# A change to a kernel

A Trainium2 kernel in raw Bass. Each change is traced through the code before it is run; then its result is given, and at the end why.

## The inputs

From the reference program:

~~~python
D_MODEL = 1024
BATCH = 1
SEQ = 256
DEPTH = 2
N_MIXERS = 2
EPS = 1e-6
ML_H = 4
ML_DV = 2 * D_MODEL // ML_H
ML_DQK = ML_DV // 2
ML_QK = ML_H * ML_DQK
ML_V = ML_H * ML_DV
ML_PROJ = 2 * ML_QK + 2 * ML_V + 2 * ML_H
ML_CHUNK = 64
CONV_K = 4
DA_DH = 64
DA_DV = 2 * DA_DH
DA_H = D_MODEL // DA_DV
DA_QK = DA_H * 2 * DA_DH
DA_PROJ = 2 * DA_QK + DA_H * DA_DV
DA_EPS = 1e-5
Q_BLOCK = 128
N_GROUPS = 4
EXPERTS_PER_GROUP = 8
N_EXPERTS = N_GROUPS * EXPERTS_PER_GROUP
TOP_K_IN_GROUP = 2
D_EXPERT = D_MODEL // 4
TOK_BLOCK = 128
kernel_name = 'hybrid_mlstm_diffattn_hmoe'
_drawn_inputs = setup_inputs
def setup_inputs(seed: int = 0) -> dict:
    key = jax.random.key(seed)
    ks = jax.random.split(key, 32)
    n_a = (DEPTH + 1) // 2
    n_b = DEPTH // 2
    D = D_MODEL
    def nrm(k, shape, scale):
        return jax.random.normal(k, shape, jnp.float32) * scale
    return {
        'x': nrm(ks[0], (BATCH, SEQ, D), 1.0),
        'norm_mix': 1.0 + nrm(ks[1], (DEPTH, D), 0.01),
        'norm_ffn': 1.0 + nrm(ks[2], (DEPTH, D), 0.01),
        'ml_w_in': nrm(ks[3], (n_a, D, ML_PROJ), D ** -0.5),
        'ml_conv': nrm(ks[4], (n_a, CONV_K, 2 * ML_QK), 0.5),
        'ml_b_i': nrm(ks[5], (n_a, ML_H), 0.1),
        'ml_b_f': jnp.linspace(3.0, 6.0, ML_H)[None, :] + nrm(ks[6], (n_a, ML_H), 0.01),
        'ml_norm': 1.0 + nrm(ks[7], (n_a, ML_V), 0.01),
        'ml_w_out': nrm(ks[8], (n_a, ML_V, D), ML_V ** -0.5),
        'da_w_in': nrm(ks[9], (n_b, D, DA_PROJ), D ** -0.5),
        'da_lq1': nrm(ks[10], (n_b, DA_DH), 0.1),
        'da_lk1': nrm(ks[11], (n_b, DA_DH), 0.1),
        'da_lq2': nrm(ks[12], (n_b, DA_DH), 0.1),
        'da_lk2': nrm(ks[13], (n_b, DA_DH), 0.1),
        'da_norm': 1.0 + nrm(ks[14], (n_b, DA_DV), 0.01),
        'da_w_out': nrm(ks[15], (n_b, DA_H * DA_DV, D), (DA_H * DA_DV) ** -0.5),
        'moe_w_group': nrm(ks[16], (DEPTH, D, N_GROUPS), D ** -0.5),
        'moe_b_group': nrm(ks[17], (DEPTH, N_GROUPS), 0.01),
        'moe_w_expert': nrm(ks[18], (DEPTH, D, N_EXPERTS), D ** -0.5),
        'moe_b_expert': nrm(ks[19], (DEPTH, N_EXPERTS), 0.01),
        'moe_w_gu': nrm(ks[20], (DEPTH, N_EXPERTS, D, 2 * D_EXPERT), D ** -0.5),
        'moe_w_down': nrm(ks[21], (DEPTH, N_EXPERTS, D_EXPERT, D), D_EXPERT ** -0.5),
        'final_norm': 1.0 + nrm(ks[22], (D,), 0.01),
    }
def setup_inputs(seed=0):
    import zlib
    import numpy as np
    out = dict(_drawn_inputs(seed))
    spreads = {}
    factors = {'ml_b_i': 64.0,
     'ml_norm': 12.755,
     'da_lq1': 6.59,
     'da_norm': 31.059,
     'moe_b_group': 26.403,
     'moe_b_expert': 10.792,
     'final_norm': 30.831,
     'norm_ffn': 6.371}
    for name, (base, spread) in spreads.items():
        noise = np.random.default_rng([zlib.crc32(name.encode()), seed]).standard_normal(out[name].shape)
        drawn = base * np.exp(spread * noise) if base else spread * noise
        out[name] = __import__('jax').numpy.asarray(drawn.astype(out[name].dtype))
    for name, factor in factors.items():
        out[name] = (out[name] * factor).astype(out[name].dtype)
    return out
~~~

## The kernel

This version passes the check below. Parts that the changes do not touch are left out, as marked.

~~~python
import math
from contextlib import ExitStack
import concourse.bass as bass
from concourse import mybir
F32 = mybir.dt.float32
F32R = mybir.dt.float32r
BF16 = mybir.dt.bfloat16
I32 = mybir.dt.int32
ALU = mybir.AluOpType
ACT = mybir.ActivationFunctionType
AX_X = mybir.AxisListType.X
P = 128
D = 1024
T = 256
NT = T // P
DC = D // P
EPS = 1e-6
HM = 4
DQK = 256
DV = 512
QC = 2 * HM * DQK // P
# ... lines 22 to 24 left out
HA = 8
# ... lines 26 to 29 left out
EG = 8
E = G * EG
F = D // 4
LOGITS = G + E
BIG = 1e30
LAMBDA_INIT = 0.8 - 0.6 * math.exp(-0.3 * 1)
UNIT = 2048
RING = 12
CH = 512
# ... lines 39 to 47 stand in the diff
W_TOP = 128
XS = NPOS + W_TOP
UE = 3
U_ML_IN = 24
U_ML_OUT = 8
U_MOE = UE * 47
U_DA_IN = 12
U_DA_OUT = 4
U0_ML_OUT = U_ML_IN
U0_MOE0 = U0_ML_OUT + U_ML_OUT
U0_DA_IN = U0_MOE0 + U_MOE
U0_DA_OUT = U0_DA_IN + U_DA_IN
U0_MOE1 = U0_DA_OUT + U_DA_OUT
U_ALL = U0_MOE1 + U_MOE
SPLIT0 = {"ml_in": 0, "ml_out": U_ML_IN}
SPLIT0["da_in"] = U_ML_IN + U_ML_OUT
SPLIT0["da_out"] = SPLIT0["da_in"] + U_DA_IN
# ... lines 65 to 71 left out
C_RANKED = N_KEPT
# ... lines 73 to 75 left out
def ranked_column(wide, base, rank):
    at = C_RANKED
    for w, b, lo, hi in COL_RUNS:
        if (w, b) == (wide, base) and lo <= rank < hi:
            return at + rank - lo
        at += hi - lo
# ... lines 82 to 98 left out
SLOT_COL = []
PARTS = []
LAST_PART = []
for _slot, (_kind, _k) in enumerate(SLOTS):
    if _kind == "kept":
        _own = [(KEPT_W, _k)]
    elif _kind == "over":
# ... lines 106 to 109 left out
    for _n, (_w, _col) in enumerate(_own):
# ... lines 111 to 113 left out
N_PART = len(PARTS)
COLS_MADE = 7 + P // KEPT_W + sum(1 + P // _w for _w, _, _, _ in COL_RUNS) + P // 32
OVER_PART = min(_n for _n, _part in enumerate(PARTS) if _part.col >= C_OVER)
RANK, CNT, CUM, LEFT, FROM, CAP, OVER, OVER_FROM, UNITS, BEFORE = range(1, 11)
C_CONV = 0
C_MLN = TAPS * QC
C_DAN = C_MLN + VC
N_COLS = C_DAN + 1
def program(nc, x, norm_mix, norm_ffn, ml_w_in, ml_conv, ml_b_i, ml_b_f, ml_norm, ml_w_out,
# ... lines 123 to 125 left out
    with ExitStack() as ctx:
# ... lines 127 to 130 left out
        ring = sb("ring", [P, RING, UNIT])
        xres = sb("xres", [P, NT, D])
        xTh = sb("xTh", [P, DC, T], F32R)
        xTl = sb("xTl", [P, DC, T], F32R)
        wh = sb("wh", [P, BUFS, CH], F32R)
        wl = sb("wl", [P, BUFS, CH], F32R)
        big = sb("big", [P, 12 * 1024])
        qkT = big[:, 0:QC * T].rearrange("p (c t) -> p c t", c=QC)
        v_sb = big[:, 4096:8192].rearrange("p (i v) -> p i v", i=NT)
        og = big[:, 8192:12288].rearrange("p (i v) -> p i v", i=NT)
        vA = big[:, 4096:6144].rearrange("p (i v) -> p i v", i=NT)
# ... lines 142 to 144 left out
        pos_row = big[:, 8960:8960 + 2 * T].rearrange("p (k t) -> p k t", k=2)
# ... lines 146 to 156 left out
        lgT = wk[0:LOGITS, 1536:1536 + T]
        gr = wk[0:HM, 0:8 * T].rearrange("h (r t) -> h r t", t=T)
        hitT = sb("hitT", [P, 2, T], F32R)
# ... lines 160 to 174 left out
        conv_u = sb("conv_u", [P, 2, T])
# ... lines 176 to 182 left out
        att_r = sb("att_r", [P, HA, 4])
        ones = sb("ones", [P, P])
        earlier = sb("earlier", [P, P])
# ... lines 186 to 197 left out
        xnh = xTh[:, :, :].rearrange("p c t -> p (c t)").rearrange("p (i d) -> p i d", i=NT)
        xnl = xTl[:, :, :].rearrange("p c t -> p (c t)").rearrange("p (i d) -> p i d", i=NT)
# ... lines 200 to 202 left out
        gT = wk[0:2 * HM, 2048:2048 + T]
# ... lines 204 to 214 left out
        ps = ctx.enter_context(nc.psum_tensor("ps", [P, 8, 512], F32))
        unit_loaded = [sem(f"unit_loaded{i}") for i in range(RING)]
        h_made = sem("h_made")
        l_made = sem("l_made")
        chunk_used = sem("chunk_used")
# ... lines 220 to 248 left out
        xl_ready = sem("xl_ready")
# ... lines 250 to 292 left out
        qk_ready = sem("qk_ready")
        vo_read = sem("vo_read")
# ... lines 295 to 327 left out
        wm_in = ml_w_in[0].rearrange("(p c) n -> p c n", c=DC)
        wd_in = da_w_in[0].rearrange("(p c) n -> p c n", c=DC)
        wm_out = ml_w_out[0].rearrange("(c p) n -> p c n", p=P)
        wd_out = da_w_out[0].rearrange("(c p) n -> p c n", p=P)
        def unit(u):
            return ring[:, u % RING, :]
        def unit_is_there(eng, u):
            eng.wait_ge(unit_loaded[u % RING], 16 * (u // RING + 1))
        block = ctx.enter_context(nc.Block())
        MIX = [("ml_in", 0, U_ML_IN), ("ml_out", U0_ML_OUT, U_ML_OUT), ("da_in", U0_DA_IN, U_DA_IN), ("da_out", U0_DA_OUT, U_DA_OUT)]
        def slot_free(sp, u):
            old = u - RING
            if old < 0:
                return
            for stage, u0, n in MIX:
                if u0 <= old < u0 + n:
                    sp.wait_ge(l_made, 4 * (SPLIT0[stage] + old - u0 + 1))
                    return
            layer = 0 if old < U0_DA_IN else 1
            slot, k = divmod(old - (U0_MOE0, U0_MOE1)[layer], UE)
            sp.wait_ge(gu_mm if k < 2 else y_mm, layer * N_PART + LAST_PART[slot] + 1)
        @block.sync
        def _(sp):
            def load(u, src, shape):
# ... lines 352 to 361 stand in the diff
            def moe(layer):
                gu = moe_w_gu[layer].rearrange("e (p c) f -> e p c f", c=DC)
                dn = moe_w_down[layer].rearrange("e (c p) n -> e p c n", c=2)
                u0 = (U0_MOE0, U0_MOE1)[layer]
                for slot, (kind, k) in enumerate(SLOTS):
                    if kind == "kept":
                        for j in range(UE):
                            src = gu[k, :, 4 * j:4 * j + 4, :] if j < 2 else dn[k, :, :, :]
                            load(u0 + UE * slot + j, src, src.shape[1])
                        continue
# ... lines 372 to 375 left out
                    at = SLOT_COL[slot]
                    e = sp.value_load(expert_of[0:1, at:at + 1], min_val=0, max_val=E - 1)
                    any_left = sp.value_load(used[0:1, at:at + 1], min_val=0, max_val=1)
                    for j in range(UE):
                        u = u0 + UE * slot + j
                        slot_free(sp, u)
                        src = gu[bass.ds(e, 1), :, 4 * j:4 * j + 4, :] if j < 2 else dn[bass.ds(e, 1), :, :, :]
                        sp.dma_start(unit(u).rearrange("p (c n) -> p c n", c=src.shape[2]),
                                     src.rearrange("e p c f -> p (e c) f"), cond=any_left).then_inc(unit_loaded[u % RING], 16)
# ... lines 385 to 387 left out
            sp.dma_start(w_gate[:], wm_in[:, :, U_ML_IN // 2 * 512:]).then_inc(w_gate_loaded, 16)
            load_in(0, wm_in, range(RING // 2))
            sp.dma_start(b_i[:], ml_b_i.rearrange("o h -> h o")).then_inc(consts_loaded, 16)
            sp.dma_start(b_f[:], ml_b_f.rearrange("o h -> h o")).then_inc(consts_loaded, 16)
            sp.dma_start(g_ffn[:], norm_ffn.rearrange("l (p c) -> p l c", c=DC)).then_inc(consts_loaded, 16)
            for layer in range(2):
                sp.dma_start(w_rout[:, layer, :, 0:G], moe_w_group[layer].rearrange("(p c) g -> p c g", c=DC)).then_inc(consts_loaded, 16)
                sp.dma_start(w_rout[:, layer, :, G:], moe_w_expert[layer].rearrange("(p c) g -> p c g", c=DC)).then_inc(consts_loaded, 16)
                for i in range(NT):
                    sp.dma_start(b_rout[:, layer, i, 0:G], moe_b_group[layer:layer + 1, :].to_broadcast([P, G])).then_inc(consts_loaded, 16)
# ... lines 398 to 407 stand in the diff
            sp.dma_start(ring[:, 0, 0:D], final_norm.rearrange("(o d) -> o d", o=1).to_broadcast([P, D])).then_inc(g_fin_loaded, 16)
            for i in range(NT):
                sp.wait_ge(out_ready, i + 1)
                sp.dma_start(out[0, i * P:(i + 1) * P, :], xn[:, i, :]).then_inc(out_stored, 16)
            sp.wait_ge(out_stored, 16 * NT)
        @block.gpsimd
        def _(pool):
            pool.dma_start(par_rows[C_CONV:C_MLN, :], ml_conv[0].rearrange("j (c p) -> (j c) p", p=P)).then_inc(par_loaded, 16)
            pool.dma_start(par_rows[C_MLN:C_DAN, :], ml_norm[0].rearrange("(c p) -> c p", p=P)).then_inc(par_loaded, 16)
# ... lines 417 to 459 left out
            at = 0
            for wide, base, lo, hi in COL_RUNS:
                table(nc.gpsimd.iota(rank_of[:, at:at + hi - lo], [[1, hi - lo]], base=lo, channel_multiplier=0,
                                     allow_small_or_imprecise_dtypes=True))
                for p0 in range(0, P, wide):
                    table(nc.gpsimd.iota(rel[p0:p0 + wide, C_RANKED + at:C_RANKED + at + hi - lo], [[0, hi - lo]], base=base + 1,
                                         channel_multiplier=1, allow_small_or_imprecise_dtypes=True))
                at += hi - lo
# ... lines 468 to 477 left out
        def _(act):
            warmed = [0]
            def warm(func):
                if warmed[0]:
                    act.wait_ge(act_warm, warmed[0])
                nc.scalar.activation(warm_out[:], warm_in[:], func).then_inc(act_warm, 1)
                warmed[0] += 1
            def norm(n):
                if n:
                    warm(ACT.Sqrt)
                for i in range(NT):
# ... lines 489 to 495 left out
                    nc.scalar.activation(st[:, 4 + i:5 + i], st[:, 2 + i:3 + i], ACT.Sqrt).then_inc(root_ready, 1)
            def evac_T(n, g_col):
                for c in range(DC):
                    act.wait_ge(xn_T, 4 * n + c // 2 + 1)
                    nc.scalar.mul(xTh[:, c, :], ps[:, 4 + c // 2, c % 2 * T:(c % 2 + 1) * T], g_col[:, c:c + 1]).then_inc(xh_ready, 1)
            def make_h(ch, c, src):
                if ch >= BUFS:
                    act.wait_ge(chunk_used, ch - (BUFS - 1))
                nc.scalar.copy(wh[:, c % BUFS, :], src).then_inc(h_made, 1)
            def first_h(u0, ch0, n=BUFS):
                unit_is_there(act, u0)
                for c in range(n):
                    make_h(ch0 + c, c, unit(u0)[:, c * CH:(c + 1) * CH])
            def output(u0, ch0, chunks, T0, n, g_cols):
                def pair(b):
                    act.wait_ge(y_T, T0 // 2 + b + 1)
                    for c in (2 * b, 2 * b + 1):
                        nc.scalar.mul(xTh[:, c % DC, :], ps[:, 4 + b % 4, c % 2 * T:(c % 2 + 1) * T], g_cols(c)).then_inc(yh_ready, 1)
                for b in range(4):
                    pair(b)
                for c in range(BUFS, 2 * chunks):
                    if c % 4 == 0:
                        unit_is_there(act, u0 + c // 4)
                    make_h(ch0 + c, c, unit(u0 + c // 4)[:, c % 4 * CH:(c % 4 + 1) * CH])
                    if c % 4 == 3 and c // 4 + 3 < chunks // 2:
                        pair(c // 4 + 3)
            def split_block(u0, ch0, nb, after, there=BUFS):
                for c in range(there if nb == 0 else 0, DC):
                    u = u0 + 2 * nb + c // 4
                    if c % 4 == 0:
                        unit_is_there(act, u)
                    make_h(ch0 + 8 * nb + c, c, unit(u)[:, c % 4 * CH:(c % 4 + 1) * CH])
                    if nb and c in AFTER:
                        after(nb - 1, AFTER.index(c))
            act.wait_ge(warm_ready, 1)
            warm(ACT.Sqrt)
# ... lines 532 to 535 left out
            def ml_after(nb, k):
                c = 4 * nb + k
                if nb < 4:
                    act.wait_ge(chunk_used, 8 * (nb + 1))
                    if c >= 2:
                        act.wait_ge(qk_ready, c - 1)
                    w = par[:, C_CONV + (TAPS - 1) * QC + c:C_CONV + (TAPS - 1) * QC + c + 1]
                    nc.scalar.mul(conv_u[:, c % 2, :], ps[:, c % 8, 0:T], w).then_inc(conv_tap, 1)
                if 0 < c <= QC:
                    act.wait_ge(conv_done, c)
                    nc.scalar.activation(qkT[:, c - 1, :], conv_u[:, (c - 1) % 2, :], ACT.Silu).then_inc(qk_ready, 1)
                if nb >= 4 and k % 2 == 0:
                    b, i = (nb - 4) % 4, k // 2
                    act.wait_ge(chunk_used, 8 * (nb + 1))
                    src = ps[:, (2 * b + i) % 8, :]
                    if nb < 8:
                        nc.scalar.copy(v_sb[:, i, b * DV:(b + 1) * DV], src).then_inc(vo_read, 1)
                    else:
                        nc.scalar.activation(og[:, i, b * DV:(b + 1) * DV], src, ACT.Sigmoid).then_inc(vo_read, 1)
# ... lines 555 to 568 left out
            warm(ACT.Exp)
# ... lines 570 to 576 left out
            first_h(U0_ML_OUT, 4 * SPLIT0["ml_out"])
            warm(ACT.Sqrt)
            for h in range(HM):
# ... lines 580 to 586 left out
                if h == HM - 2:
                    act.wait_ge(hms, 1)
                    nc.scalar.activation(st[:, 16:22], st[:, 8:14], ACT.Sqrt).then_inc(hroot, 1)
            act.wait_ge(hms, 2)
            nc.scalar.activation(st[:, 22:24], st[:, 14:16], ACT.Sqrt).then_inc(hroot, 1)
            output(U0_ML_OUT, 4 * SPLIT0["ml_out"], VC, 0, 0, lambda c: par[:, C_MLN + c:C_MLN + c + 1])
            def experts(layer):
                n0 = layer * N_PART
                def window(n):
# ... lines 596 to 602 left out
                    at = act.value_load(first_at[0:1, part.col:part.col + 1], min_val=0, max_val=XS - part.wide)
                    nc.scalar.copy(xw[:, n % 2, :, 0:part.wide], Xs[:, :, bass.ds(at, part.wide)]).then_inc(xw_ready, 1)
                def y_high(n):
                    part = PARTS[n]
                    act.wait_ge(y_mm, n0 + n + 1)
                    nc.scalar.copy(yh[:, 0:8 * part.wide], ps[:, 7, 0:8 * part.wide]).then_inc(yh_made, 1)
# ... lines 609 to 614 left out
                for n, part in enumerate(PARTS):
# ... lines 616 to 624 left out
            def moe(layer):
# ... lines 626 to 628 left out
                warm(ACT.Exp)
                act.wait_ge(log_mm, layer + 1)
                nc.scalar.copy(lgT, ps[0:LOGITS, 0, 0:T]).then_inc(lgT_ready, 1)
                nc.scalar.copy(xnh, xn).then_inc(xnh_ready, 1)
# ... lines 633 to 636 left out
                act.wait_ge(ediff, layer + 1)
                nc.scalar.activation(st[:, 28:30], st[:, 26:28], ACT.Exp).then_inc(eexp, 1)
                warm(ACT.Silu)
                for c in range(0, DC, 2):
                    act.wait_ge(gath_mm, DC * layer + c + 1)
                    nc.scalar.mul(Xs[:, c, 0:NPOS], ps[:, c, :], g_ffn[:, layer, c:c + 1]).then_inc(xs_act, 1)
                experts(layer)
            moe(0)
            norm(2)
# ... lines 646 to 659 stand in the diff
                if h >= 2:
                    act.wait_ge(aw_T, h - 1)
                for i in range(NT):
                    seg = slice(i * P, (2 * i + 1) * P)
                    for c in range(2):
                        k = 4 * b + 2 * i + c
                        nc.scalar.activation(ew[:, b, c, seg], ps[:, 2 * (1 - b) + c, seg], ACT.Exp,
                                             bias=st[:, 16 + k:17 + k], scale=DH ** -0.5,
                                             accum_out=st[:, 24 + k:25 + k]).then_inc(aex, 1)
            def keep_turned(h):
                act.wait_ge(aw_T, h + 1)
                nc.scalar.copy(awT[h], ps[:, 6, 0:384]).then_inc(awT_ready, 1)
            def head_squares(h):
                act.wait_ge(apv_read, h + 1)
                if h:
                    act.wait_ge(att_sq, h)
                for i in range(NT):
                    sq = nc.scalar.activation(conv_u[:, i, 0:DVA], og[:, i, h * DVA:(h + 1) * DVA], ACT.Square,
                                              accum_out=st[:, 40 + HA * i + h:41 + HA * i + h])
                sq.then_inc(att_sq, 1)
            def values_kept(b, i):
                act.wait_ge(chunk_used, 4 * SPLIT0["da_in"] + 8 * (b + 5))
                nc.scalar.copy(vA[:, i, b * 512:(b + 1) * 512], ps[:, 4 + i, :]).then_inc(vo_read, 1)
            def half_root(half):
# ... lines 684 to 725 stand in the diff
            output(U0_DA_OUT, 4 * SPLIT0["da_out"], HA, VC, 2, lambda c: lam_s[:, 6:7])
            moe(1)
            norm(4)
        @block.vector
        def _(dve):
            steps = [0]
            def done(ins):
                steps[0] += 1
                ins.then_inc(dve_step, 1)
# ... lines 735 to 747 left out
            def evac_T(n, g_col):
                for c in range(DC):
                    if c % 2 == 0:
                        dve.wait_ge(xh_ready, DC * n + c + 2)
                    nc.vector.scalar_tensor_tensor(out=xTl[:, c, :], in0=ps[:, 4 + c // 2, c % 2 * T:(c % 2 + 1) * T],
                                                   scalar=g_col[:, c:c + 1], in1=xTh[:, c, :].bitcast(F32),
                                                   op0=ALU.mult, op1=ALU.subtract).then_inc(xl_ready, 1)
            def make_l(ch, c, src):
                dve.wait_ge(h_made, ch + 1)
                b = c % BUFS
                nc.vector.tensor_tensor(wl[:, b, :], src, wh[:, b, :].bitcast(F32), ALU.subtract).then_inc(l_made, 1)
            def first_l(u0, ch0, n=BUFS):
                for c in range(n):
                    make_l(ch0 + c, c, unit(u0)[:, c * CH:(c + 1) * CH])
            def output(u0, ch0, chunks, T0, n, g_cols):
                def pair(b):
                    dve.wait_ge(yh_ready, T0 + 2 * b + 2)
                    for c in (2 * b, 2 * b + 1):
                        nc.vector.scalar_tensor_tensor(out=xTl[:, c % DC, :], in0=ps[:, 4 + b % 4, c % 2 * T:(c % 2 + 1) * T],
                                                       scalar=g_cols(c), in1=xTh[:, c % DC, :].bitcast(F32),
# ... lines 768 to 770 left out
                for c in range(BUFS, 2 * chunks):
                    make_l(ch0 + c, c, unit(u0 + c // 4)[:, c % 4 * CH:(c % 4 + 1) * CH])
                    if c % 4 == 3 and c // 4 + 3 < chunks // 2:
                        pair(c // 4 + 3)
                residual(n, chunk_used, ch0 + 2 * chunks)
            def split_block(u0, ch0, nb, after, there=BUFS):
                for c in range(there if nb == 0 else 0, DC):
                    make_l(ch0 + 8 * nb + c, c, unit(u0 + 2 * nb + c // 4)[:, c % 4 * CH:(c % 4 + 1) * CH])
                    if nb and c in AFTER:
                        after(nb - 1, AFTER.index(c))
# ... lines 781 to 803 left out
            nc.vector.tensor_copy(gT, ps[0:2 * HM, 7, 0:T]).then_inc(gates_copied, 1)
            def ml_after(nb, k):
# ... lines 806 to 809 left out
                src = ps[:, c % 8, 0:T]
                dve.wait_ge(conv_tap, c + 1)
                for tap in range(TAPS - 2, -1, -1):
                    lag = TAPS - 1 - tap
                    w = par[:, C_CONV + tap * QC + c:C_CONV + tap * QC + c + 1]
                    ins = nc.vector.scalar_tensor_tensor(out=u[:, lag:T], in0=src[:, 0:T - lag], scalar=w,
                                                         in1=u[:, lag:T], op0=ALU.mult, op1=ALU.add)
# ... lines 817 to 820 left out
            for nb in range(12):
# ... lines 822 to 833 left out
                if nb == 6:
                    dve.wait_ge(gates_sel, 1)
                    nc.vector.tensor_scalar(gr[:, 0, :], ps[0:HM, 7, 0:T], b_i[:, 0:1], None, ALU.add).then_inc(gates_read, 1)
                    nc.vector.tensor_scalar(gr[:, 4, :], ps[0:HM, 7, T:2 * T], b_f[:, 0:1], None, ALU.add).then_inc(gates_read, 1)
# ... lines 838 to 854 left out
            for h in range(HM):
                R = ps[:, h // 2, (h % 2) * T:(h % 2 + 1) * T]
                nc.vector.tensor_tensor(wT[:, h, 0:P], R[:, 0:P], neg_ts[:], ALU.add)
                nc.vector.tensor_copy(wT[:, h, P:T], R[:, P:T])
                nc.vector.tensor_tensor(wT[:, h, T:T + P], R[:, P:T], neg_ts[:], ALU.add).then_inc(dm_ready, 1)
            def head_out(h):
# ... lines 861 to 867 left out
                for i in range(NT):
                    sl = og[:, i, h * DV:(h + 1) * DV]
                    dve.wait_ge(vo_read, 8 + 2 * h + i + 1)
# ... lines 871 to 882 left out
            for h in range(HM):
# ... lines 884 to 889 left out
                if h == 1:
                    first_l(U0_ML_OUT, 4 * SPLIT0["ml_out"])
# ... lines 892 to 897 left out
            output(U0_ML_OUT, 4 * SPLIT0["ml_out"], VC, 0, 0, lambda c: par[:, C_MLN + c:C_MLN + c + 1])
            def per(k):
                return per_expert[:, k:k + 1]
            def columns(bank, layer, lo, hi, made, known):
                n, own = hi - lo, slice(lo, hi)
# ... lines 903 to 926 left out
            def experts(layer):
                n0 = layer * N_PART
                def a_turned(n):
# ... lines 930 to 934 left out
                    at = dve.value_load(first_at[0:1, part.col:part.col + 1], min_val=0, max_val=XS - part.wide)
                    dve.wait_ge(a_T, n0 + n + 1)
                    nc.vector.tensor_tensor(aT[:, :, 0:part.wide], ps[:, 6, 0:2 * part.wide].rearrange("p (k s) -> p k s", k=2),
                                            w_row[:, :, bass.ds(at, part.wide)].to_broadcast([P, 2, part.wide]), ALU.mult).then_inc(aT_ready, 1)
# ... lines 939 to 951 left out
                for n, part in enumerate(PARTS):
# ... lines 953 to 969 left out
            def moe(layer):
# ... lines 971 to 980 left out
                def first_max(dst, vals, mx, k, tmp):
# ... lines 982 to 984 left out
                    done(nc.vector.tensor_tensor(dst, tmp, st[:, 22:24].rearrange("p (i o) -> p i o", o=1).to_broadcast([P, NT, k]), ALU.is_equal))
# ... lines 986 to 1026 left out
                kept = slice(0, N_KEPT)
# ... lines 1028 to 1072 left out
            first_l(U0_DA_IN, 4 * SPLIT0["da_in"])
            evac_T(2, g_mix[:, 1, :])
            def maxima(h):
                k = 4 * (h % 2)
                dve.wait_ge(asc_mm, h + 1)
                for i in range(NT):
                    red = nc.vector.tensor_reduce(st[:, 8 + k + 2 * i:10 + k + 2 * i], ps[:, 2 - k // 2:4 - k // 2, i * P:(2 * i + 1) * P], AX_X, ALU.max)
                done(red)
                nc.vector.tensor_scalar(st[:, 16 + k:20 + k], st[:, 8 + k:12 + k], -DH ** -0.5, None, ALU.mult).then_inc(asc_max, 1)
            def combine(h):
                b = h % 2
                dve.wait_ge(aex, 4 * (h + 1))
                done(nc.vector.reciprocal(att_r[:, h, :], st[:, 24 + 4 * b:28 + 4 * b]))
                done(nc.vector.scalar_tensor_tensor(out=st[:, 56:58], in0=st[:, 24 + 4 * b:28 + 4 * b:2], scalar=lam_s[:, 5:6],
                                                    in1=att_r[:, h, 1:4:2], op0=ALU.mult, op1=ALU.mult))
                for i in range(NT):
                    seg = slice(i * P, (2 * i + 1) * P)
                    nc.vector.scalar_tensor_tensor(out=ew[:, b, 0, seg], in0=ew[:, b, 1, seg], scalar=st[:, 56 + i:57 + i], in1=ew[:, b, 0, seg],
                                                   op0=ALU.mult, op1=ALU.add).then_inc(aw_ready, 1)
                dve.wait_ge(aw_ready, 2 * h + 2)
            def head_out_att(h):
                dve.wait_ge(apv, h + 1)
                for i in range(NT):
                    mul = nc.vector.tensor_scalar(og[:, i, h * DVA:(h + 1) * DVA], ps[:, VALUE_BANK[h], i * P:(i + 1) * P],
                                                  att_r[:, h, 2 * i:2 * i + 1], None, ALU.mult)
                mul.then_inc(apv_read, 1)
            def half_squares(half):
                own = st[:, 40:56].rearrange("p (i h) -> p i h", i=NT)[:, :, half * HA // 2:(half + 1) * HA // 2]
                dve.wait_ge(att_sq, HA // 2 * (half + 1))
                nc.vector.tensor_scalar(own, own, 1.0 / DVA, DA_EPS, ALU.mult, ALU.add).then_inc(hms, 1)
            def half_out(half):
                own = st[:, 40:56].rearrange("p (i h) -> p i h", i=NT)[:, :, half * HA // 2:(half + 1) * HA // 2]
                dve.wait_ge(hroot, 3 + half)
                done(nc.vector.reciprocal(own, own))
                for i in range(NT):
# ... lines 1108 to 1137 stand in the diff
            moe(1)
            norm(4)
        @block.tensor
        def _(pe):
            def split_mm(dst, lhs, rhs, start, stop):
                pe.matmul(dst, lhs[0], rhs[0], start=start, stop=False)
                pe.matmul(dst, lhs[1], rhs[0], start=False, stop=False)
                return pe.matmul(dst, lhs[0], rhs[1], start=False, stop=stop)
            def input_T(n):
                if n:
                    pe.wait_ge(res_done, 4 * n)
                for i in range(NT):
                    pe.wait_ge(xn_ready, NT * n + i + 1)
                    for c in range(DC):
                        col = (c % 2) * T + i * P
# ... lines 1153 to 1160 left out
                if n == 0:
                    pe.wait_ge(xl_ready, DC)
            def x_tile(c, i):
                return xTh[:, c, i * P:(i + 1) * P], xTl[:, c, i * P:(i + 1) * P]
            def w_chunk(ch, cols=slice(0, CH)):
                return wh[:, ch % BUFS, cols], wl[:, ch % BUFS, cols]
            def project_T(ch0, nb, n):
                for c in range(DC):
                    if nb == 0:
                        pe.wait_ge(xl_ready, DC * n + c + 1)
                    ch = ch0 + 8 * nb + c
                    pe.wait_ge(l_made, ch + 1)
                    for cc in range(4):
                        mm = split_mm(ps[:, (nb % 2) * 4 + cc, 0:T], w_chunk(ch, slice(cc * P, (cc + 1) * P)),
                                      (xTh[:, c, :], xTl[:, c, :]), c == 0, c == DC - 1)
                    mm.then_inc(chunk_used, 1)
            def project(ch0, nb, bank):
                for c in range(DC):
                    ch = ch0 + 8 * nb + c
                    pe.wait_ge(l_made, ch + 1)
                    for i in range(NT):
                        mm = split_mm(ps[:, bank + i, :], x_tile(c, i), w_chunk(ch), c == 0, c == DC - 1)
                    mm.then_inc(chunk_used, 1)
            def output(ch0, chunks, T0, to_T, before):
                def pair(b):
                    if b >= 4:
                        pe.wait_ge(yl_ready, T0 + 2 * b - 6)
                    for c in (2 * b, 2 * b + 1):
                        before(c)
                        for i in range(NT):
                            mm = to_T(ps[:, 4 + b % 4, c % 2 * T + i * P:c % 2 * T + (i + 1) * P], c, i)
# ... lines 1192 to 1194 left out
                for c in range(chunks):
                    pe.wait_ge(yl_ready, T0 + c + 1)
                    for half in range(2):
                        ch = ch0 + 2 * c + half
                        pe.wait_ge(l_made, ch + 1)
                        for i in range(NT):
                            mm = split_mm(ps[:, 2 * i + half, :], x_tile(c % DC, i), w_chunk(ch), c == 0, c == chunks - 1)
                        mm.then_inc(chunk_used, 1)
# ... lines 1203 to 1207 left out
            for c in range(DC):
                mm = split_mm(ps[:, 7, 0:T], (wg_h[:, c, :], wg_l[:, c, :]), (xTh[:, c, :], xTl[:, c, :]), c == 0, c == DC - 1)
            mm.then_inc(gates_mm, 1)
            def gate_parts():
                pe.wait_ge(vo_read, 12)
                pe.wait_ge(gate_rows, 1)
                pe.wait_ge(gate_emt, 1)
                for i in range(NT):
                    for k, row in enumerate((5, 7)):
                        mm = pe.transpose(ps[:, 3, (2 * i + k) * HM:(2 * i + k + 1) * HM], gr[:, row, i * P:(i + 1) * P], ident[0:HM, 0:HM])
                mm.then_inc(gate_cols_mm, 1)
                for h in range(HM):
                    mm = pe.matmul(ps[:, h // 2, (h % 2) * T:(h % 2 + 1) * T], ident[0:HM, h:h + 1].to_broadcast([HM, P]), gr[:, 1, :], start=True, stop=True)
                mm.then_inc(rows_bcast, 1)
                pe.wait_ge(qk_ready, QC)
            def scores(h):
                if h >= 2:
                    pe.wait_ge(s_ready, h - 1)
                for s in range(2):
                    for c in range(2):
                        q, k = qkT[:, 2 * h + c, s * P:T], qkT[:, QC // 2 + 2 * h + c, s * P:(s + 1) * P]
                        mm = pe.matmul(ps[:, 2 + h % 2, s * T:s * T + T - s * P], k, q, start=(c == 0), stop=(c == 1))
                mm.then_inc(sc_mm, 1)
            for nb in range(12):
                if nb < 4:
# ... lines 1233 to 1236 left out
                    project_T(0, nb, 0)
                    continue
# ... lines 1239 to 1243 left out
                else:
                    pe.wait_ge(vo_read, 2 * (nb - 7))
# ... lines 1246 to 1248 left out
                if nb == 5:
                    pe.wait_ge(conv_done, 16)
                    for g in range(2):
                        mm = pe.matmul(ps[0:HM, 7, g * T:(g + 1) * T], ident[0:2 * HM, g * HM:(g + 1) * HM], gT, start=True, stop=True)
# ... lines 1253 to 1255 left out
            for h in range(HM):
                if h + 1 < HM:
                    scores(h + 1)
                if h < 2:
                    pe.wait_ge(vo_read, 14 + 2 * h)
# ... lines 1261 to 1263 left out
                for i in range(NT):
                    for s in range(i + 1):
                        lhs = sT[:, h % 2, (i + s) * P:(i + s + 1) * P]
                        pe.matmul(ps[:, h % 2, i:i + 1], lhs, ones[:, 0:1], start=(s == 0), stop=(s == i))
                for i in range(NT):
                    for s in range(i + 1):
                        lhs = sT[:, h % 2, (i + s) * P:(i + s + 1) * P]
                        mm = pe.matmul(ps[:, 4 + 2 * (h % 2) + i, :], lhs, v_sb[:, s, h * DV:(h + 1) * DV], start=(s == 0), stop=(s == i))
# ... lines 1272 to 1277 left out
            def ml_to_T(dst, c, i):
                return pe.matmul(dst, og[:, i, c * P:(c + 1) * P], diag[:, c // 4, i, :], start=True, stop=True)
            output(4 * SPLIT0["ml_out"], VC, 0, ml_to_T, ml_before)
            def experts(layer):
                n0, u0 = layer * N_PART, (U0_MOE0, U0_MOE1)[layer]
                opened = set()
                def gate_up(n):
# ... lines 1285 to 1287 left out
                    for c in range(DC):
                        u = u0 + UE * part.slot + c // 4
                        if part.first and c % 4 == 0:
                            unit_is_there(pe, u)
                        cols = unit(u)[:, c % 4 * CH:(c % 4 + 1) * CH]
# ... lines 1293 to 1313 left out
                def put(n):
# ... lines 1315 to 1318 left out
                    for i in range(NT):
                        for y in (yh, yl):
                            for sub in range(w // 32):
                                for r in range(P // w):
                                    q = r * (w // 32) + sub
                                    mm = pe.matmul(ps[:, q, i * 256:(i + 1) * 256], hitT[w * r:w * (r + 1), n % 2, i * P:(i + 1) * P],
                                                   y[w * r:w * (r + 1), sub * 256:(sub + 1) * 256], start=(q not in opened),
                                                   stop=(n == N_PART - 1 and y is yl), tile_position=(w * r, 0), skip_group_check=True)
                                    opened.add(q)
                    mm.then_inc(put_mm, 1)
                def down(n):
                    part = PARTS[n]
                    w = part.wide
                    u = u0 + UE * part.slot + 2
# ... lines 1333 to 1337 left out
                    for k in range(2):
                        for r in range(P // w):
                            cols = unit(u)[:, k * D + r * 8 * w:k * D + (r + 1) * 8 * w]
# ... lines 1341 to 1373 left out
            def moe(layer):
                input_T(2 * layer + 1)
                pe.wait_ge(small_split, 2 + layer)
                for c in range(DC):
                    pe.wait_ge(xl_ready, DC * (2 * layer + 1) + c + 1)
                    mm = split_mm(ps[:, 0, 0:T], (wr_h[:, c, :], wr_l[:, c, :]), (xTh[:, c, :], xTl[:, c, :]), c == 0, c == DC - 1)
# ... lines 1380 to 1406 left out
                pe.wait_ge(xs_act, 4 * layer + 2)
                for k in range(2):
                    for i in range(NT):
                        mm = pe.matmul(ps[:, 2, k * T + i * P:k * T + (i + 1) * P], st[:, 56 + 2 * k + i:57 + 2 * k + i].to_broadcast([P, P]), ident[:],
                                       start=True, stop=True)
                mm.then_inc(pos_mm, 1)
                pe.wait_ge(xs_act, 4 * layer + 4)
                pe.wait_ge(xs_dve, 4 * layer + 4)
                experts(layer)
# ... lines 1416 to 1422 stand in the diff
                    for c in range(2):
                        bank = ps[:, 2 - 2 * (h % 2) + c, :]
                        lo, hi = i * P, (2 * i + 1) * P
                        part = slice(c * DH, (c + 1) * DH)
                        pe.matmul(bank[:, lo:hi], qkT[part, h, i * P:(i + 1) * P], qkT[part, HA + h, 0:(i + 1) * P],
                                  start=True, stop=False, skip_group_check=True)
                        mm = pe.matmul(bank[:, hi - P:hi], ident_b[:], neg_qk[:], start=False, stop=True, skip_group_check=True)
                mm.then_inc(asc_mm, 1)
            def turn_probs(h):
# ... lines 1432 to 1439 stand in the diff
            def values(h):
                pe.wait_ge(awT_ready, h + 1)
                if 0 < h and VALUE_BANK[h] == VALUE_BANK[h - 1]:
                    pe.wait_ge(apv_read, h)
                for i in range(NT):
                    for s in range(i + 1):
# ... lines 1446 to 1457 stand in the diff
                if g in TURN_AT:
# ... lines 1459 to 1478 stand in the diff
                values(h)
            def da_before(c):
                if c % (HA // 2) == 0:
                    pe.wait_ge(y_ready, 2 * HM + (2 if c == 0 else 4))
            output(4 * SPLIT0["da_out"], HA, VC, lambda dst, c, i: pe.transpose(dst, og[:, i, c * P:(c + 1) * P], ident[:]), da_before)
            moe(1)
CONSTS = 16 * (3 + 2 * 6 + 4)
_INS = ['x', 'norm_mix', 'norm_ffn', 'ml_w_in', 'ml_conv', 'ml_b_i', 'ml_b_f', 'ml_norm', 'ml_w_out',
        'da_w_in', 'da_lq1', 'da_lk1', 'da_lq2', 'da_lk2', 'da_norm', 'da_w_out',
        'moe_w_group', 'moe_b_group', 'moe_w_expert', 'moe_b_expert', 'moe_w_gu', 'moe_w_down', 'final_norm']
def kernel(**inputs):
# ... lines 1490 to 1498 left out
    args.append(nc.dram_tensor("out_0_dram", (1, T, D), F32, kind="ExternalOutput").ap())
# ... lines 1500 to 1502 left out
~~~

## The check

Each version is built for the chip and then run in the instruction-level simulator with its race detector on. The run must end, and the outputs must be finite and agree with the reference within bounds. A version can fail by a data race, a semaphore race, a deadlock, NaN or inf, wrong values, a read of memory that it has not written, or a refusal by the build. The simulator fills memory that was never written with NaN and refuses most reads of bytes that still belong to an earlier tile.

## Change 1, to the kernel above

~~~diff
--- before.py
+++ after.py
@@ -39,9 +39,11 @@
 BUFS = 4
 ML_FIRST = 2
 AFTER = (2, 4, 6, 7)
-SCORES_AT = (3, 6, 8, 11, 13, 16, 18, 20)
-TURN_AT = (9, 10, 11, 13, 16, 18, 20, 23)
-VALUES_AT = (17, 19, 21, 22)
+DA_BLOCKS = (0, 2, 1, 3, 4, 5)
+QK_BANK = (4, 6, 4, 4)
+SCORES_AT = (3, 8, 12, 16, 18, 21, 24, 26)
+TURN_AT = (8, 12, 16, 18, 21, 24, 26, 29)
+VALUES_AT = (25, 27, 28, 30)
 VALUE_BANK = (7, 7, 7, 7, 7, 0, 1, 2)
 AHEAD = 3
 NPOS = 2 * T
@@ -352,10 +354,10 @@
                 slot_free(sp, u)
                 dst = unit(u).rearrange("p (c n) -> p c n", c=shape)
                 sp.dma_start(dst, src).then_inc(unit_loaded[u % RING], 16)
-            def load_in(u0, w, blocks):
-                for nb in blocks:
+            def load_in(u0, w, blocks, u_block=0):
+                for n, nb in enumerate(blocks):
                     for k in range(2):
-                        load(u0 + 2 * nb + k, w[:, 4 * k:4 * k + 4, nb * CH:(nb + 1) * CH], 4)
+                        load(u0 + 2 * (u_block + n) + k, w[:, 4 * k:4 * k + 4, nb * CH:(nb + 1) * CH], 4)
             def load_out(u0, w, units):
                 for k in range(units):
                     load(u0 + k, w[:, 2 * k:2 * k + 2, :], 2)
@@ -398,10 +400,10 @@
                     sp.dma_start(b_rout[:, layer, i, G:], moe_b_expert[layer:layer + 1, :].to_broadcast([P, E])).then_inc(consts_loaded, 16)
             for n, src in enumerate((da_lq1, da_lk1, da_lq2, da_lk2)):
                 sp.dma_start(lam_in[:, n, :], src.to_broadcast([P, DH])).then_inc(consts_loaded, 16)
-            load_in(0, wm_in, range(RING // 2, U_ML_IN // 2))
+            load_in(0, wm_in, range(RING // 2, U_ML_IN // 2), RING // 2)
             load_out(U0_ML_OUT, wm_out, U_ML_OUT)
             moe(0)
-            load_in(U0_DA_IN, wd_in, range(U_DA_IN // 2))
+            load_in(U0_DA_IN, wd_in, DA_BLOCKS)
             load_out(U0_DA_OUT, wd_out, U_DA_OUT)
             moe(1)
             sp.wait_ge(res_done, 16)
@@ -646,14 +648,8 @@
             first_h(U0_DA_IN, 4 * SPLIT0["da_in"])
             evac_T(2, g_mix[:, 1, :])
             def da_after(nb, k):
-                if nb < 4:
-                    c = 4 * nb + k
-                    act.wait_ge(chunk_used, 4 * SPLIT0["da_in"] + 8 * (nb + 1))
-                    nc.scalar.copy(qkT[:, c, :], ps[:, c % 8, 0:T]).then_inc(qk_ready, 1)
-                elif k % 2 == 0:
-                    b, i = nb - 4, k // 2
-                    act.wait_ge(chunk_used, 4 * SPLIT0["da_in"] + 8 * (nb + 1))
-                    nc.scalar.copy(vA[:, i, b * 512:(b + 1) * 512], ps[:, 4 * b + i, :]).then_inc(vo_read, 1)
+                act.wait_ge(chunk_used, 4 * SPLIT0["da_in"] + 8 * (nb + 1))
+                nc.scalar.copy(qkT[:, 4 * DA_BLOCKS[nb] + k, :], ps[:, QK_BANK[nb] + k // 2, k % 2 * T:(k % 2 + 1) * T]).then_inc(qk_ready, 1)
             def exps(h):
                 b = h % 2
                 act.wait_ge(asc_max, h + 1)
@@ -684,42 +680,36 @@
                 act.wait_ge(hms, 3 + half)
                 own = st[:, 40:56].rearrange("p (i h) -> p i h", i=NT)[:, :, half * HA // 2:(half + 1) * HA // 2]
                 nc.scalar.activation(own, own, ACT.Sqrt).then_inc(hroot, 1)
-            for nb in range(3):
+            for nb in range(2):
                 split_block(U0_DA_IN, 4 * SPLIT0["da_in"], nb, da_after)
             warm(ACT.Exp)
-            for g in range(24):
-                nb, c = 3 + g // 8, g % 8
+            for g in range(32):
+                nb, c = 2 + g // 8, g % 8
                 u = U0_DA_IN + 2 * nb + c // 4
                 if c % 4 == 0:
                     unit_is_there(act, u)
                 make_h(4 * SPLIT0["da_in"] + 8 * nb + c, c, unit(u)[:, c % 4 * CH:(c % 4 + 1) * CH])
-                if g == 3:
+                at = g - AHEAD
+                if at in (0, 8, 16):
                     for k in range(4):
-                        da_after(2, k)
-                at = g - AHEAD
-                if at == 8:
-                    for k in range(4):
-                        da_after(3, k)
-                if at == 16:
+                        da_after(1 + at // 8, k)
+                if at == 24:
                     for i in range(NT):
                         values_kept(0, i)
-                if at in TURN_AT and TURN_AT.index(at) < HA - 2:
+                if at in TURN_AT:
                     keep_turned(TURN_AT.index(at))
-                if at == 9:
-                    exps(2)
-                elif at in SCORES_AT and at != 8:
+                if at in SCORES_AT:
                     exps(SCORES_AT.index(at))
-                if at in VALUES_AT[:2]:
-                    head_squares(VALUES_AT.index(at))
-            keep_turned(6)
+                if at in SCORES_AT[6:]:
+                    head_squares(SCORES_AT.index(at) - 6)
             head_squares(2)
+            keep_turned(7)
             head_squares(3)
-            keep_turned(7)
-            warm(ACT.Sqrt)
-            half_root(0)
             first_h(U0_DA_OUT, 4 * SPLIT0["da_out"], 3)
             values_kept(1, 0)
             make_h(4 * SPLIT0["da_out"] + 3, 3, unit(U0_DA_OUT)[:, 3 * CH:4 * CH])
+            warm(ACT.Sqrt)
+            half_root(0)
             for h in range(4, HA):
                 head_squares(h)
             half_root(1)
@@ -1108,30 +1098,30 @@
                     o = og[:, i, half * HA // 2 * DVA:(half + 1) * HA // 2 * DVA].rearrange("p (h v) -> p h v", h=HA // 2)
                     r = st[:, 40 + HA * i + half * HA // 2:40 + HA * i + (half + 1) * HA // 2].rearrange("p (h o) -> p h o", o=1)
                     nc.vector.tensor_tensor(o, o, r.to_broadcast([P, HA // 2, DVA]), ALU.mult).then_inc(y_ready, 1)
-            for nb in range(3):
+            for nb in range(2):
                 split_block(U0_DA_IN, 4 * SPLIT0["da_in"], nb, lambda nb, k: None)
-            for g in range(24):
-                nb, c = 3 + g // 8, g % 8
+            for g in range(32):
+                nb, c = 2 + g // 8, g % 8
                 make_l(4 * SPLIT0["da_in"] + 8 * nb + c, c, unit(U0_DA_IN + 2 * nb + c // 4)[:, c % 4 * CH:(c % 4 + 1) * CH])
                 at = g - AHEAD
                 if at in SCORES_AT:
-                    maxima(SCORES_AT.index(at))
-                    if at != 8:
-                        combine(SCORES_AT.index(at))
-                if at == 9:
-                    combine(2)
-                if at in VALUES_AT[:2]:
-                    head_out_att(VALUES_AT.index(at))
+                    h = SCORES_AT.index(at)
+                    maxima(h)
+                    if h >= 6:
+                        head_out_att(h - 6)
+                    combine(h)
             head_out_att(2)
             head_out_att(3)
             half_squares(0)
             first_l(U0_DA_OUT, 4 * SPLIT0["da_out"], 3)
             dve.wait_ge(chunk_used, 4 * SPLIT0["da_in"] + 8 * 6)
             nc.vector.tensor_copy(vA[:, 1, 512:1024], ps[:, 5, :]).then_inc(vo_read, 1)
+            make_l(4 * SPLIT0["da_out"] + 3, 3, unit(U0_DA_OUT)[:, 3 * CH:4 * CH])
+            head_out_att(4)
+            head_out_att(5)
             half_out(0)
-            make_l(4 * SPLIT0["da_out"] + 3, 3, unit(U0_DA_OUT)[:, 3 * CH:4 * CH])
-            for h in range(4, HA):
-                head_out_att(h)
+            head_out_att(6)
+            head_out_att(7)
             half_squares(1)
             half_out(1)
             output(U0_DA_OUT, 4 * SPLIT0["da_out"], HA, VC, 2, lambda c: lam_s[:, 6:7])
@@ -1416,7 +1406,7 @@
             moe(0)
             input_T(2)
             def a_scores(h):
-                pe.wait_ge(qk_ready, QC + max(12, HA + h + 1))
+                pe.wait_ge(qk_ready, QC + 8 + 8 * (h // 4))
                 if h >= 2:
                     pe.wait_ge(aex, 4 * (h - 1))
                 for i in range(NT):
@@ -1432,8 +1422,6 @@
                 pe.wait_ge(aw_ready, 2 * h + 2)
                 if h:
                     pe.wait_ge(awT_ready, h)
-                else:
-                    pe.wait_ge(qk_ready, QC + 15)
                 for n in range(3):
                     mm = pe.transpose(ps[:, 6, n * P:(n + 1) * P], ew[:, h % 2, 0, n * P:(n + 1) * P], ident[:])
                 mm.then_inc(aw_T, 1)
@@ -1446,12 +1434,23 @@
                         mm = pe.matmul(ps[:, VALUE_BANK[h], i * P:(i + 1) * P], awT[h][:, (i + s) * P:(i + s + 1) * P],
                                        vA[:, s, h * DVA:(h + 1) * DVA], start=(s == 0), stop=(s == i))
                 mm.then_inc(apv, 1)
-            for nb in range(3):
-                if nb == 2:
-                    pe.wait_ge(qk_ready, QC + 4)
-                project_T(4 * SPLIT0["da_in"], nb, 2)
-            for g in range(24):
-                nb, c = 3 + g // 8, g % 8
+            def project_half_banks(nb, c):
+                ch = 4 * SPLIT0["da_in"] + 8 * nb + c
+                if nb == 0:
+                    pe.wait_ge(xl_ready, DC * 2 + c + 1)
+                pe.wait_ge(l_made, ch + 1)
+                for cc in range(4):
+                    dst = ps[:, QK_BANK[nb] + cc // 2, cc % 2 * T:(cc % 2 + 1) * T]
+                    lhs = w_chunk(ch, slice(cc * P, (cc + 1) * P))
+                    pe.matmul(dst, lhs[0], xTh[:, c, :], start=(c == 0 and cc % 2 == 0), stop=False, skip_group_check=True)
+                    pe.matmul(dst, lhs[1], xTh[:, c, :], start=False, stop=False, skip_group_check=True)
+                    mm = pe.matmul(dst, lhs[0], xTl[:, c, :], start=False, stop=(c == DC - 1), skip_group_check=True)
+                mm.then_inc(chunk_used, 1)
+            for nb in range(2):
+                for c in range(DC):
+                    project_half_banks(nb, c)
+            for g in range(32):
+                nb, c = 2 + g // 8, g % 8
                 ch = 4 * SPLIT0["da_in"] + 8 * nb + c
                 if g in SCORES_AT:
                     a_scores(SCORES_AT.index(g))
@@ -1459,20 +1458,16 @@
                     turn_probs(TURN_AT.index(g))
                 if g in VALUES_AT:
                     values(VALUES_AT.index(g))
-                if g == 0:
-                    pe.wait_ge(qk_ready, QC + 8)
-                if g == 8:
-                    pe.wait_ge(qk_ready, QC + 14)
-                if g == 16:
+                if g in (0, 8, 16):
+                    pe.wait_ge(qk_ready, QC + (4, 12, 16)[g // 8])
+                if g == 24:
                     pe.wait_ge(vo_read, 18)
+                if g < 16:
+                    project_half_banks(nb, c)
+                    continue
                 pe.wait_ge(l_made, ch + 1)
-                if g < 8:
-                    for cc in range(4):
-                        mm = split_mm(ps[:, 4 + cc, 0:T], w_chunk(ch, slice(cc * P, (cc + 1) * P)),
-                                      (xTh[:, c, :], xTl[:, c, :]), c == 0, c == DC - 1)
-                else:
-                    for i in range(NT):
-                        mm = split_mm(ps[:, 4 + i, :], x_tile(c, i), w_chunk(ch), c == 0, c == DC - 1)
+                for i in range(NT):
+                    mm = split_mm(ps[:, 4 + i, :], x_tile(c, i), w_chunk(ch), c == 0, c == DC - 1)
                 mm.then_inc(chunk_used, 1)
             pe.wait_ge(vo_read, 20)
             for h in range(4, HA):
~~~

### Trace

1. Hunks in order:
   - Constants: DA_BLOCKS, QK_BANK=(4,6,4,4) and new SCORES_AT, TURN_AT, VALUES_AT.
   - `load_in`: numbers units by position, fetches weight columns by block.
   - SP calls: ML second half passes `RING // 2`; DA uses DA_BLOCKS.
   - ACT `da_after`: reads halves of banks QK_BANK[nb] and the next one, writes qkT, increments qk_ready.
   - ACT schedule: two split blocks, then 32 steps; tail reordered.
   - DVE schedule: same 32 steps; `maxima`, `head_out_att`, `combine` regrouped; tail reordered.
   - PE `a_scores`: wait becomes QC+8 or QC+16. `turn_probs` loses the wait on QC+15.
   - PE `project_half_banks`: replaces `project_T` for DA, two 256-column halves per bank, with waits on xl_ready and l_made.
   - PE loop: waits qk_ready QC+4, +12, +16 and vo_read 18.

2. Loads. With DA_BLOCKS, units 2n and 2n+1 carry block 0, 2, 1, 3, 4, 5. The second ML call gives `u0 + 2 * (6 + n) + k` for nb=6+n, so the old numbers stand. RING//2 = 6 matches the first call, `range(RING // 2)` with u_block 0. Unit counts and unit_loaded totals are unchanged.

3. qkT destinations. `qkT[:, 4 * DA_BLOCKS[nb] + k, :]` puts nb=0 in 0..3, nb=1 in 8..11, nb=2 in 4..7 and nb=3 in 12..15. `a_scores` reads `qkT[part, h, ...]` and `HA + h`. Heads 0..3 need nb=0 and 1, that is qk_ready 16+8=24; heads 4..7 need 32. The new waits give exactly those values.

4. Do two accumulation groups in one bank spoil each other? At c=0, cc=0 the first matmul has start=True and clears the bank's bits. cc=1 uses start=False on columns 256..511, whose bits are now clear, so its first matmul overwrites and the next two add. The Trainium skill's PSUM page allows exactly this: the flag on the first matmul in the bank only, with later groups on disjoint columns. cc=2 and 3 repeat it in the next bank. The arithmetic holds.

5. What held banks 4 and 5 before block 0? `input_T(2)` transposes x, and `evac_T(2, g_mix[:, 1, :])` drains it. ACT reads `ps[:, 4 + c // 2, c % 2 * T:(c % 2 + 1) * T]` into xTh, and DVE reads the same bytes into xTl. So c=0,1 come from bank 4, c=2,3 from bank 5, c=4,5 from bank 6 and c=6,7 from bank 7. The removed `project_T(4 * SPLIT0["da_in"], nb, 2)` wrote `(nb % 2) * 4 + cc`, banks 0..3 at nb=0, away from these.

6. First trip of the new function, nb=0, c=0. The waits are `pe.wait_ge(xl_ready, DC * 2 + c + 1)`, that is 17, and l_made >= base+1. Evacuations 0 and 1 contribute 16, so 17 says only that DVE finished c=0. cc=0 then writes bank 4 columns 0..255, cc=1 writes bank 4 columns 256..511, and cc=2,3 write bank 5.

7. At that point DVE still has c=1 to read from bank 4 columns 256..511, and c=2,3 from bank 5. Its wait for c=0, `xh_ready, DC * n + c + 2`, proves ACT has done c=0 and 1 only, so ACT may still be reading c=2,3 in bank 5.

8. Does another wait close this? The l_made wait does not: on DVE `first_l(U0_DA_IN, ...)` stands before `evac_T(2, ...)`, so the first four chunks are counted before any evacuation. `input_T` ends in `if n == 0:` with `pe.wait_ge(xl_ready, DC)`, so the full-evacuation wait applies to n=0 only. `if g in (0, 8, 16):` comes after both blocks. Lines 1153 to 1160 are left out. They sit inside `input_T`, where the passing code needed no full wait for n=2 because its target was banks 0..3. Nothing printed orders the write after the remaining reads.

9. Consequence: once xl_ready is 17, DVE goes on to c=1 while PE starts on the same bank. The overlap covers the same bytes as well as the bank and partitions. The skill's PSUM page says a TensorE write against a VectorE read of one bank and quadrant is not arbitrated but raises a collision error. If PE wins, xTl for c=1 is formed from projection sums.

10. Middle trips. Block 1 (banks 6,7): c=0 of nb=1 follows nb=0 c=7, which waited for xl_ready 24, so c=4..7 are drained. Block 2 reuses banks 4,5 after qk_ready QC+4 at g=0, which is da_after(0). Block 3 waits QC+12, after da_after(2). g=16 waits QC+16, after da_after(3). These close.

11. Bank 6 as turn bank: `turn_probs(0)` at g=8 waits aw_ready 2, which follows a_scores(0) and its qk_ready 24, so da_after(1) has read banks 6,7. That closes the removed QC+15 wait. Bank 7 for values(0) at g=25 is covered likewise.

12. Deadlock. At g=8 PE needs da_after(2), issued on ACT at g=11. make_h there needs chunk_used through g=7, which PE has done. Near the end, values(2) at g=28 needs apv_read 2, given by head_out_att(1) on DVE at g=29. make_h for g=29 needs chunks through g=25. values(3) at g=30 needs head_out_att(2) after DVE's g=31, and make_h for g=31 needs g=27. `keep_turned(7)` comes after the loop, since 29+3=32. No cycle appears.

13. Weighing: steps 6 to 9 leave the first DA projection writing banks 4 and 5 while the evacuation of c=1..3 is still unordered. It holds on any schedule, since the one wait guarantees c=0 only. Wrong values could follow, but the race detector would meet the unordered pair first. The forecast is a data race in PSUM.

Verdict before the run: it fails with a data race (chance of passing: 4 in 100).

### Result

The version failed with a data race.

~~~text
PsumBankConflict: PSUM bank conflict (core 0): PE WRITE(ps) and the earlier DVE READ(ps) both use PSUM bank 4, partitions 0-31, and nothing orders them: the earlier instruction is DVE instruction #650 and engine PE is only synchronized with DVE instructions through #649.
Prior Instruction I-10104 : DVE TensorScalarPtr out=[dt.float32r@xTl_set+256:[[2048, 128], [1, 256]]] in=[dt.float32@ps_set+2304:[[4096, 128], [1, 256]], dt.float32@g_mix_set+9:[[16, 128], [1, 1]], dt.float32@xTh_set+256:[[2048, 128], [1, 256]]] op0=AluOpType.mult reverse0=False op1=AluOpType.subtract reverse1=False apply_transpose=False is_tensor_scalar_addr=False is_scalar_tensor_tensor=True is_tensor_tensor_scan=False negate_second_output=False  update:S[xl_ready]++1
Current Instruction I-16349 :  PE Matmult wait:S[l_made]>=129 out=[dt.float32@ps_set+2048:[[4096, 128], [1, 256]]] in=[dt.float32r@xTh_set:[[2048, 128], [1, 256]], dt.float32r@wh_set:[[2048, 128], [1, 128]]] start_tensor_calc=True stop_tensor_calc=False tile_size=(128, 128) tile_position=(0, 0) 
~~~

## Trying a fix

Steps 6 to 8 found it. The prior DVE read, `ps_set+2304` into `xTl_set+256`, is evacuation c=1 in bank 4. The PE write at `ps_set+2048`, with `l_made` 129, is cc=0 of chunk 0, ordered only through c=0, DVE #649. Evacuations 0 to 3 must finish first.

~~~diff
--- before.py
+++ after.py
@@ -1438,5 +1438,5 @@
                 ch = 4 * SPLIT0["da_in"] + 8 * nb + c
                 if nb == 0:
-                    pe.wait_ge(xl_ready, DC * 2 + c + 1)
+                    pe.wait_ge(xl_ready, DC * 2 + max(c + 1, 4))
                 pe.wait_ge(l_made, ch + 1)
                 for cc in range(4):
~~~

The first chunk now waits for `xl_ready` 20, so DVE has finished its reads of banks 4 and 5. DVE's own wait for `xh_ready` 20 before c=2 puts ACT's reads behind it too. Banks 6 and 7 stay covered by 24 at c=7. No evacuation needs a projection, so no cycle arises. What remains is a second fault hidden by the first, chiefly where left-out lines place `awT` and `ew` under the new schedule. Chance of passing: 85 in 100.

The patched version passed the check.

The pass confirms that waiting for evacuations 0 to 3 orders every bank 4 and 5 read before the projection; the patched version was not run on a chip. The patch cures the fault. It gives up the overlap of the matmuls of chunks 0 to 2 with evacuations 1 to 3. Bank 4 alone needs 18; 20 is needed only from cc=2 of chunk 0 on, where bank 5 is first written. The forecast's risk over `awT` and `ew` was a guess at left-out lines; no fault showed there.

## Why change 1 failed

The deciding rule is in the Trainium skill's PSUM page: two engines must not be in one bank and quadrant together, even at disjoint columns. If the two accesses overlap in time, a chip raises a collision error and can return wrong data. Before the change, `(nb % 2) * 4 + cc` kept the first block in banks 0 to 3, and banks 4 to 7 were reached only after the wait for all eight evacuations.

The trace in hindsight. Steps 5 to 8 decided it, and they hold. Step 8 rested partly on the left-out lines 1153 to 1160 of `input_T`; the message settles that doubt for DVE. Step 9's same-byte overlap applies to the cc=1 write; the reported pair is cc=0, at disjoint columns, which the bank rule also covers. The overlap with ACT's reads of bank 5 in step 7 is not shown by the message. The patched version passed, which agrees with steps 10 to 12: the check met no race in the later blocks and no deadlock.

To carry over. When a change moves a matmul's destination to other PSUM banks, list which other engines still read or write each new bank in the quadrants that the matmul writes, and check that the waits before the first matmul there cover the last of those accesses, not only the operand chunk that matmul needs.
